# A change to a kernel

A Trainium2 kernel in Tile. Each change is traced through the code before it is run; then its result is given, and at the end why.

## The inputs

From the reference program:

~~~python
D_MODEL = 1024
BATCH = 1
SEQ = 256
DEPTH = 2
GRID_W = 64
WIN_H_MAX = 8
WIN_W = 16
COL_BLOCK = 16
COL_SLAB = 32
NA_HEADS = 8
NA_HEAD_DIM = 64
NA_WIDTH = NA_HEADS * NA_HEAD_DIM
GLA_HEADS = 4
GLA_DK = 64
GLA_DV = 128
GLA_QK_WIDTH = GLA_HEADS * GLA_DK
GLA_V_WIDTH = GLA_HEADS * GLA_DV
GLA_GATE_RANK = 16
GLA_TAU = 16.0
GLA_CHUNK = 64
MIX_WIDTH = NA_WIDTH + GLA_V_WIDTH
IN_SPLITS = (NA_WIDTH, NA_WIDTH, NA_WIDTH,
             GLA_QK_WIDTH, GLA_QK_WIDTH,
             GLA_V_WIDTH, GLA_V_WIDTH,
             GLA_GATE_RANK, GLA_GATE_RANK)
IN_WIDTH = sum(IN_SPLITS)
D_FF = 2816
EPS = 1e-6
NEG_INF = -1e30
D_MIX = D_MODEL
HEAD_DIM = 64
FOX_WIDTH = D_MIX // 4
DIL_WIDTH = D_MIX // 4
HGRN_WIDTH = D_MIX // 2
FOX_HEADS = FOX_WIDTH // HEAD_DIM
DIL_HEADS = DIL_WIDTH // HEAD_DIM
HGRN_EXPAND = 128
HGRN_HEADS = HGRN_WIDTH // HGRN_EXPAND
HGRN_VDIM = HGRN_WIDTH // HGRN_HEADS
HGRN_FDIM = HGRN_HEADS * HGRN_EXPAND
HGRN_CHUNK = 64
Q_BLOCK = 128
def setup_inputs(seed=0):
    out = dict(first_inputs(seed))
    for name, value in second_inputs(seed + 1).items():
        if name != "x":
            out[name + "_2"] = value
    return out
def setup_inputs(seed=0):
    import zlib
    import numpy as np
    out = dict(_drawn_inputs(seed))
    spreads = {}
    factors = {'ffn1_norm': 3.252,
     'na_gain': 2.78,
     'b_gate_f': 3.546,
     'b_gate_b': 3.711,
     'gla_gain': 5.325,
     'ffn2_norm': 5.462,
     'ffn1_norm_2': 4.959,
     'mix_norm_2': 3.894,
     'hgrn_lower_bounds_2': 33.114,
     'hgrn_out_norm_2': 27.297,
     'ffn2_norm_2': 5.774,
     'final_norm_2': 8.327}
    for name, (base, spread) in spreads.items():
        noise = np.random.default_rng([zlib.crc32(name.encode()), seed]).standard_normal(out[name].shape)
        drawn = base * np.exp(spread * noise) if base else spread * noise
        out[name] = jnp.asarray(drawn.astype(out[name].dtype))
    for name, factor in factors.items():
        out[name] = (out[name] * factor).astype(out[name].dtype)
    return out
~~~

## The kernel

This version passes the check below. Parts that the changes do not touch are left out, as marked.

~~~python
import numpy as np
from contextlib import ExitStack
import concourse.bacc as _bacc
import concourse.bass as bass
import concourse.tile as tile
from concourse import mybir
from concourse._compat import with_exitstack
from concourse.bass_utils import run_bass_kernel_spmd as _run
from concourse.masks import make_identity
F32 = mybir.dt.float32
F32R = mybir.dt.float32r
I32 = mybir.dt.int32
AF = mybir.ActivationFunctionType
OP = mybir.AluOpType
AX = mybir.AxisListType
PSUM = bass.MemoryType.PSUM
T, D, F = 256, 1024, 2816
P = 128
# ... lines 19 to 21 left out
NK = D // P
# ... lines 23 to 27 left out
def lay_in(w, seq, rows):
    r = np.concatenate([w[:, a:b] for _, a, b in rows], 1)
    parts = []
# ... lines 31 to 54 left out
ROWS1 = [("code", 3072, 3104), ("nav", 1024, 1536), ("gv", 2048, 2560)]
SEQ1, OFF1, W1 = plan(ROWS1, 3, [0, ("gk", 1792, 2), ("gq", 1536, 2), 1,
                                 *[(n, o, 1, j) for j in range(4) for n, o in (("naq", 0), ("nak", 512))], 2,
                                 ("gate", 2560, 4)])
ROWS2 = [("ff", 768, 772), ("dqk", 772, 1284), ("fdv", 512, 768), ("fdv", 1284, 1540), ("hi", 2564, 3076)]
SEQ2, OFF2, W2 = plan(ROWS2, 4, [("hq", 1540, 4), ("hf", 2052, 4), 0, 1, ("fq", 0, 2), ("fk", 256, 2), 2, 3,
                                 ("gate", 3076, 4)])
# ... lines 62 to 69 stand in the diff
        self.c = c
# ... lines 71 to 73 left out
        self.jobs = []
        self.hilo = {}
        self.raw = {}
        self.loaded = self.split = self.next = self.spawned = 0
    def fire(self, key, delay=0.0):
        self.events[key] = self.now + delay
    def fired(self, key):
        return self.events.get(key, 1e30) <= self.now
# ... lines 82 to 96 stand in the diff
            n = self.jobs[self.split][1]
# ... lines 98 to 105 stand in the diff
        for t in sorted(self.tasks, key=lambda t: t[:2]):
# ... lines 107 to 119 left out
    def run(self):
# ... lines 121 to 123 left out
        while self.next < N or self.tasks:
# ... lines 125 to 128 left out
            if cur is not None:
                if next(cur, cur) is cur:
                    cur = None
                    self.next += 1
                    self.prefetch()
                continue
            later = [t[3] for t in self.tasks]
            later += [self.events[k] for t in self.tasks for k in t[4] if k in self.events]
            if self.next < N:
                later += [self.events[k] for k in self.jobs[self.next][2] if k in self.events]
            later = [x for x in later if x > self.now]
# ... lines 140 to 146 stand in the diff
    for x in r.shape[1:]:
# ... lines 148 to 155 left out
def block(c, ps, hi, lo, x, first, last):
# ... lines 157 to 162 left out
def bank(c, name, tag="ps"):
    return c.ps.tile([P, 512], F32, tag=tag, bufs={"ps": 5, "acc": 3}[tag], name=name)
def t2(c, name, dt=F32):
    return c.wk.tile([P, 512], dt, tag="t2", bufs=5, name=name)
def t1(c, name, dt=F32):
    return c.wk.tile([P, T], dt, tag="t1", bufs=7, name=name)
def hi_lo(c, src, hi, lo):
    c.nc.scalar.activation(hi, src, AF.Copy)
    c.nc.vector.tensor_tensor(lo, src, hi.bitcast(F32), op=OP.subtract)
# ... lines 172 to 185 left out
def token_sums(c, out, parts):
    for i in range(2):
        for j, p in enumerate(parts):
            mm(c, out[:, i:i + 1], p[:, i * P:(i + 1) * P], c.ones, j == 0, j == len(parts) - 1)
def spread(c, r, name):
    pb = bank(c, "psR")
    for i in range(2):
        mm(c, pb[:, i * P:(i + 1) * P], r[:, i:i + 1].to_broadcast([P, P]), c.ident)
    rb = c.wk.tile([P, T], F32, tag="rb", bufs=2, name=name)
    c.nc.vector.tensor_copy(rb, pb[:, :T])
    return rb
class Stage:
    def __init__(self, c, n, gcol):
        self.c, self.n, self.gcol = c, n, gcol
        self.x = self.r = self.rb = None
        self.final = None
    def gain(self, k):
        if self.final is not None:
            return self.c.fprod[:, k:k + 1]
        return self.c.gains[:, self.gcol + k:self.gcol + k + 1]
    def feed(self, k):
# ... lines 207 to 213 stand in the diff
            self.x = two(c)
        xs, g = c.x[:, k], self.gain(k)
# ... lines 216 to 222 stand in the diff
            self.sq = c.wk.tile([P, 2, T], F32, tag="sqs", bufs=1, name="sqs")
        xs = c.x[:, k]
        for j in range(1 if self.final is None else 2):
            s = 1.0 if j == 0 else c.gains[:, self.final + k:self.final + k + 1]
            d = self.sq[:, j] if k == 0 else t1(c, "sq")
            nc.scalar.activation(d, xs, AF.Square, scale=s)
            if k:
                adder.tensor_tensor(self.sq[:, j], self.sq[:, j], d, op=OP.add)
    def norm(self, delay):
        c, nc = self.c, self.c.nc
        yield delay
        ps = bank(c, "psN")
        token_sums(c, ps[:, 0:2], [self.sq[:, 0]])
        if self.final is not None:
            token_sums(c, ps[:, 2:4], [self.sq[:, 1]])
        r = rstd_of(c, ps[:, 0:2], 2, 1.0 / D)
        if self.final is not None:
            r1, ms = r, c.sp.tile([P, 8], F32, tag="ms2", bufs=1, name="ms2")
            nc.vector.tensor_tensor(ms[:, 0:2], ps[:, 2:4], r1[:, 0:2], op=OP.mult)
            nc.vector.tensor_tensor(ms[:, 0:2], ms[:, 0:2], r1[:, 0:2], op=OP.mult)
# ... lines 243 to 252 stand in the diff
                yield 2.0
                g = c.gains[:, self.final + k:self.final + k + 1]
                nc.vector.scalar_tensor_tensor(c.x[:, k], c.x[:, k], g, r1b, op0=OP.mult, op1=OP.mult)
    def group_jobs(self, src, i, done, first, fine=0):
        c = self.c
        ks = range(NK)
        def step(hi, lo):
            ps = bank(c, "acc", "ps" if first and i in (2, 3) else "acc")
            def run(ps, hi, lo, ks):
# ... lines 262 to 293 left out
    def out_jobs(self, srcs, order, rhs, key, scale, after):
# ... lines 295 to 299 left out
        def step(t, hi, lo):
            for j in range(8):
# ... lines 302 to 307 left out
                if b == seen[g][-1]:
                    xs = c.x[:, g]
# ... lines 310 to 316 left out
class Ffn(Stage):
# ... lines 318 to 323 left out
    def spawn(self):
        pass
    def gate(self, n, ps):
# ... lines 327 to 330 left out
        nc.vector.tensor_tensor(t, t, self.rb, op=OP.mult)
        nc.scalar.activation(s, t, AF.Silu)
        c.pool_mark = nc.gpsimd.tensor_tensor(s, s, self.rb, op=OP.mult).ins
        self.s = s
    def up(self, n, ps):
# ... lines 336 to 339 left out
            self.h = c.mp.tile([P, NF, 2 * T], F32R, tag="big", name="hT")
# ... lines 341 to 347 stand in the diff
        c, nc = self.c, self.c.nc
# ... lines 349 to 352 left out
        def chunk(a, b, s, kt, hi, lo):
            w = b - a
            if kt == 0:
                self.acc = [bank(c, "wi", "acc") for i in range(2)]
# ... lines 357 to 384 left out
    def rows(self, a, b, s, acc):
# ... lines 386 to 389 left out
        for i in range(2):
            dst = self.big[:, i * self.W + a:i * self.W + b]
            if (s + i) % 2:
# ... lines 393 to 399 stand in the diff
            yield [(self.n, "r")]
        self.space()
        t = total(c, ps)
        if name == "gate":
            nc.vector.tensor_tensor(t, t, self.rb, op=OP.mult)
            s = self.gate(t, self.cols(self.gate_at + j * T, T))
# ... lines 406 to 412 stand in the diff
            nc.vector.tensor_tensor(t, t, self.rb, op=OP.mult)
            nc.scalar.activation(dst.rearrange("p (j r c) -> p r j c", j=4, r=4),
                                 t.rearrange("p (r j c) -> p r j c", r=4, j=4), AF.Copy, scale=scale)
        elif scale == 1.0:
            nc.vector.tensor_tensor(dst, t, self.rb, op=OP.mult)
            if name == "hq":
# ... lines 419 to 425 stand in the diff
    def cols(self, o, n):
        o += 2 * self.W
        return self.big[:, o:o + n]
    def have(self, *names):
        out = []
        for x in names:
            if x in self.off:
                out += [(self.n, "chunk", s) for s in self.off[x][2]]
# ... lines 434 to 436 left out
    def heads_T(self, name, off, n, dst, scale):
        c, nc = self.c, self.c.nc
        for j0 in range(0, n, 2):
# ... lines 440 to 445 left out
            else:
                nc.scalar.activation(dst[:, j0 * T:(j0 + 2) * T], ps, AF.Copy, scale=scale)
    def to_mixT(self, i, y, f0):
        c = self.c
        pt = bank(c, "psY")
        for h in range(4):
# ... lines 452 to 458 stand in the diff
    def mix_ready(self):
        if self.m is None:
            self.m = two(self.c)
            self.c.dr.fire((self.n, "mix"))
    def exp_ln(self, after):
        if self.table is None:
            with self.c.tc.issue_after(after.ins):
                self.table = self.c.nc.scalar.preload_act_table_set("natural_log_exp_and_others").ins
    def act(self, out, src, func, **kw):
        r = self.c.nc.scalar.activation(out, src, func, **kw)
        if self.table is not None:
            self.c.tc.add_manual_dep(r.ins, self.table.name, mybir.DependencyInfo(
                mybir.DependencyClass.NoSync, mybir.DependencyReason.DATA), reason="table set")
    def turned(self, ys):
# ... lines 473 to 479 stand in the diff
                for i in range(2):
# ... lines 481 to 487 stand in the diff
        self.exp_ln(nc.scalar.activation(e, z, AF.Abs))
        self.act(e, e, AF.Exp, scale=-1.0)
        self.act(e, e, AF.Ln, bias=1.0)
        nc.vector.scalar_tensor_tensor(out, z, 0.0, e, op0=OP.min, op1=OP.subtract)
    def cumulate(self, C, u0, g):
        c, nc = self.c, self.c.nc
        for u in range(2):
            for i in range(2):
                nc.vector.tensor_tensor_scan(C[:, u0 + u, i, 1:], g[:, u * T + i * P:u * T + (i + 1) * P], c.zeros, 0.0,
                                             OP.add, OP.add)
    LEVELS = (5, 6, 4, 3, 2, 1, 0, 7)
    def elements(self, differences, finish, free):
        dr = self.c.dr
        last = None
        for k, m in enumerate(self.LEVELS + (None,)):
            if k >= free:
                yield [(self.n, "done", self.LEVELS[k - free])]
            if m is not None:
# ... lines 506 to 514 stand in the diff
        dirs = ((0, 1),) if causal else ((0, 1), (1, 0))
# ... lines 516 to 521 left out
        for m in order:
# ... lines 523 to 526 left out
            half = causal and m in (5, 4, 3, 2, 1, 0)
            w = 32 if half else 64
            for g in range(2):
# ... lines 530 to 560 left out
                else:
                    mask = masks[:, (4, 3, 2, 1, 0, None, 5).index(m)].unsqueeze(1).to_broadcast([P, 4, 64])
                    if half:
# ... lines 564 to 567 left out
                if m == 0:
                    for b in range(2):
                        q = slice(b * 64, b * 64 + 64)
                        nc.vector.tensor_copy(at[q, :, 2 * g:2 * g + 2, q], mg[g][q])
# ... lines 572 to 578 stand in the diff
            ps = bank(c, "psO")
            cross = [(n, si) for n, (si, ti) in enumerate(dirs) if ti == i]
# ... lines 581 to 591 left out
    def head_norm(self, i, ps):
        c, nc = self.c, self.c.nc
        sq = t2(c, "sq")
# ... lines 595 to 637 left out
class Mixer1(Mixer):
# ... lines 639 to 645 left out
    def spawn(self):
        dr = self.c.dr
        self.before_values = [(self.n, "na")]
        dr.spawn(self.gla(), 0)
        dr.spawn(self.na(), 1)
        dr.spawn(self.slabs(), -2)
# ... lines 652 to 656 left out
    def place(self, name, j):
        o, scale = {"gk": (0, 1.0), "gq": (512, 0.125), "naq": (1024, 0.125), "nak": (2048, 1.0)}[name]
        return self.cols(o + j * T, T), scale, name == "naq"
    def prepare(self):
# ... lines 661 to 667 stand in the diff
            src = bass.AP(tensor=rp.tensor, offset=(l * 8 + h) * 465 + 4 * 31 - 16, ap=[[31, 7], [0, 16], [1, 64]])
# ... lines 669 to 671 left out
        for h in range(8):
            for r in range(4):
                base = sk[h, 3 - r, 0, 15:63]
                src = bass.AP(tensor=base.tensor, offset=base.offset, ap=[[63, 16], [1024, 4], [1, 48]])
                p0 = (h % 2) * 64 + r * 16
# ... lines 677 to 683 stand in the diff
                                        b0[:, :, :, x0:x0 + 32].rearrange("p a w k -> p (a w) k"),
                                        c.nam[:, j].unsqueeze(1).to_broadcast([P, 16, 32]), op=OP.add)
        c.dr.fire((self.n, "prep"))
    def gla(self):
        c, nc = self.c, self.c.nc
        yield self.have("code") + [(self.n, "prep")]
# ... lines 690 to 693 left out
        ps = bank(c, "psC")
# ... lines 695 to 701 stand in the diff
            for u in range(2):
                mm(c, z[:, u * T:(u + 1) * T], self.wg[:, (2 * j + u) * P:(2 * j + u + 1) * P], ct)
# ... lines 704 to 712 left out
        def differences(m):
# ... lines 714 to 743 left out
        c.dr.spawn(self.elements(differences, finish, 4), -2)
        yield from self.linear_attention(side(0), side(1), ((0, 2), (1, 3)), c.mk, False, "gv", 5120)
    def slabs(self):
# ... lines 747 to 749 left out
        for j in range(4):
            c0 = min(max(16 * j - 8, 0), 32)
            for r in range(4):
# ... lines 753 to 759 stand in the diff
        qT, kT = self.cols(1024, 1024), self.cols(2048, 1024)
        Vs = self.cols(3072, 2048).rearrange("p (j n) -> p j n", j=4)
        PTs = []
        def scores(hp):
            ps = bank(c, "psS")
            for h in range(2):
                hs = slice(h * 64, h * 64 + 64)
# ... lines 767 to 771 left out
            S = c.wk.tile([P, 512], F32, tag="na", bufs=4, name="S")
            Sv = S.rearrange("p (j k) -> p j k", j=4)
            nc.vector.tensor_tensor(Sv, ps.rearrange("p (j k) -> p j k", j=4),
                                    self.B[:, :, hp].rearrange("p j w k -> p j (w k)"), op=OP.add)
# ... lines 776 to 781 left out
            nc.vector.tensor_tensor(Sv, Sv, sm.unsqueeze(2).to_broadcast([P, 4, P]), op=OP.mult)
            PTs.append(S)
# ... lines 784 to 796 stand in the diff
            ps = bank(c, "psN")
# ... lines 798 to 802 left out
                           PTs[hp][:, j * P + h * 64:j * P + h * 64 + 64])
# ... lines 804 to 814 stand in the diff
            y = PTs[2 * p + 1]
            for q in range(2):
                g = c.cg[:, l * 4 + 2 * p + q:l * 4 + 2 * p + q + 1]
                qs = slice(q * T, q * T + T)
                nc.vector.scalar_tensor_tensor(y[:, qs], po[p][:, qs], g, rnb, op0=OP.mult, op1=OP.mult)
# ... lines 820 to 826 stand in the diff
# ... lines 827 to 831 left out
    def spawn(self):
        dr = self.c.dr
        dr.spawn(self.hgrn(), 0)
        dr.spawn(self.attention(), 1)
# ... lines 836 to 845 left out
    def prepare(self):
# ... lines 847 to 853 stand in the diff
# ... lines 854 to 857 left out
        def per_head(x, j):
            return x[:, 2 * j:2 * j + 2].unsqueeze(2).to_broadcast([P, 2, T])
# ... lines 860 to 862 left out
        for j in range(2):
# ... lines 864 to 866 left out
            last = nc.scalar.activation(e, z, AF.Abs)
# ... lines 868 to 904 left out
        def parts(x, m):
# ... lines 906 to 908 left out
        def differences(m):
# ... lines 910 to 912 left out
            if m == 7:
                k0, q1 = slice(0, 8, 2), slice(1, 8, 2)
# ... lines 915 to 936 left out
    def attention(self):
# ... lines 938 to 947 left out
        for i in range(2):
            v = self.proj(i, "dqk").rearrange("p (h d) -> p h d", h=8)
            x1, x2 = v[:, :, 0:8], v[:, :, 8:16]
            cb = c.cs[:, 0, i].unsqueeze(1).to_broadcast([P, 8, 8])
            sb = c.cs[:, 1, i].unsqueeze(1).to_broadcast([P, 8, 8])
            rt = t2(c, "rope")
            r = [rt[:, j * 64:(j + 1) * 64].rearrange("p (h d) -> p h d", h=8) for j in range(4)]
            for dst, x, y in ((r[0], x1, cb), (r[1], x2, sb), (r[2], x2, cb), (r[3], x1, sb)):
# ... lines 956 to 966 stand in the diff
            ps = bank(c, "psS")
            i = min(n, 1)
            heads = [(0, 0), (0, 1), (1, 0), (1, 1)] if n == 0 else [(n - 1, 0), (n - 1, 1)]
            nh = len(heads)
# ... lines 971 to 990 left out
            E = c.wk.tile([P, 512], F32, tag="na", bufs=4, name="E")
# ... lines 992 to 1001 left out
        def values(hpar, n, E, heads, sm):
# ... lines 1003 to 1005 left out
            for j, (kind, hp) in enumerate(heads):
                pos = kind * 4 + 2 * hp + hpar
# ... lines 1008 to 1013 left out
            nc.vector.tensor_tensor(y[:, g0:g0 + nh], po[:, :nh * 64].rearrange("p (h d) -> p h d", d=64),
                                    sm[:, :nh].unsqueeze(2).to_broadcast([P, nh, 64]), op=OP.mult)
        units = [(hpar, n) for n in range(3) for hpar in range(2)]
        live = {}
        for k in range(len(units) + 2):
# ... lines 1019 to 1022 left out
            if 0 <= k - 1 < len(units):
# ... lines 1024 to 1040 stand in the diff
    yield 20.0
    cm = c.cp.tile([P, 1792], F32R, tag="bias", name="M2")
    c.m0 = [cm[:, 0:512], cm[:, 512:1024]]
# ... lines 1044 to 1071 stand in the diff
    for i in range(2):
        nc.vector.tensor_scalar(ang[:, i], fr, pf[:, i:i + 1], None, op0=OP.mult)
    big = float(3 << 22)
    nc.vector.tensor_scalar(k, ang, float(1 / (2 * np.pi)), big, op0=OP.mult, op1=OP.add)
    nc.vector.tensor_scalar(k, k, big, None, op0=OP.subtract)
    for x in PI2:
        nc.vector.scalar_tensor_tensor(ang, k, -x, ang, op0=OP.mult, op1=OP.add)
    nc.vector.tensor_scalar(ang, ang, 3.1415925, -3.1415925, op0=OP.min, op1=OP.max)
    with c.tc.issue_after(c.dr.mark):
        nc.scalar.activation(c.cs[:, 1], ang, AF.Sin)
        nc.scalar.activation(ang, ang, AF.Abs)
        nc.vector.tensor_scalar(ang, ang, -1.0, float(np.pi / 2), op0=OP.mult, op1=OP.add)
        nc.scalar.activation(c.cs[:, 0], ang, AF.Sin)
    c.dr.fire("set2")
# ... lines 1086 to 1092 stand in the diff
    nc.vector.tensor_tensor(w, u, v, op=OP.add)
    nc.vector.reciprocal(w, w)
    nc.vector.tensor_tensor(u, u, w, op=OP.mult)
    nc.vector.tensor_tensor(v, v, w, op=OP.mult)
    nc.vector.tensor_tensor(v, u, v, op=OP.add)
    nc.vector.tensor_tensor(v, v, u, op=OP.subtract)
    nc.vector.tensor_scalar(v, v, 0.0, 1.0 - 1e-6, op0=OP.max, op1=OP.min)
    nc.vector.tensor_scalar(u, v, -1.0, 1.0, op0=OP.mult, op1=OP.add)
# ... lines 1101 to 1105 left out
    nc.vector.tensor_tensor(v, v, small, op=OP.add)
    c.oml, c.lnl, c.lnoml = u, v, w
class Final:
    def __init__(self, c, gcol):
        self.c, self.gcol = c, gcol
    def feed(self, k):
        c, nc = self.c, self.c.nc
        if k == 0:
            self.sq = t1(c, "fsq")
# ... lines 1115 to 1134 stand in the diff
    nc = c.nc = tc.nc
    c.tc, c.a, c.out = tc, a, out
    c.cp = ctx.enter_context(tc.tile_pool(name="cp", bufs=1))
    c.mp = ctx.enter_context(tc.tile_pool(name="mp", bufs=1))
    c.wp = ctx.enter_context(tc.tile_pool(name="wp", bufs=4))
    c.wk = ctx.enter_context(tc.tile_pool(name="wk", bufs=2))
    c.sp = ctx.enter_context(tc.tile_pool(name="sp", bufs=4))
# ... lines 1142 to 1151 stand in the diff
    nc.gpsimd.memset(c.nhalf, -0.5)
    c.ones = c.cp.tile([P, 1], F32, tag="ones", name="ones")
# ... lines 1154 to 1164 stand in the diff
             "final": lambda n, s: Final(c, FCOL[s[1]])}
    made = [kinds[s[0]](n, s) for n, s in enumerate(stages)]
    for n in range(len(stages) - 1):
        if stages[n][0] == "final":
            nxt, f = made[n + 1], FCOL[stages[n][1]]
            nxt.final = f
            c.fprod = c.cp.tile([P, NK], F32, tag="fprod", name="fprod")
            nc.vector.tensor_tensor(c.fprod, c.gains[:, f:f + NK], c.gains[:, nxt.gcol:nxt.gcol + NK], op=OP.mult)
            made[n] = nxt
# ... lines 1174 to 1193 left out
    for n, s in enumerate(stages):
        first = len(dr.jobs)
        if s[0] == "ffn":
            made[n].add_jobs(a[f"gu_{s[2]}{s[1]}"][s[3]], a[f"wd_{s[2]}{s[1]}"][s[3]], after(n))
        elif s[0] == "mix":
            made[n].add_jobs(s[2], after(n))
        else:
            continue
        src, w, keys, step = dr.jobs[first]
        def begin(hi, lo, n=n, step=step):
            r = step(hi, lo)
# ... lines 1205 to 1221 stand in the diff
          [t for l in range(2) for t in (("ffn", 1, b, l), ("mix", b, l), ("ffn", 2, b, l))] + [("final", b)]]
NORMS = [(b, w, l) for b in (1, 2) for l in range(2) for w in (1, "m", 2)]
GCOL = {n: 8 * j for j, n in enumerate(NORMS)}
FCOL = {b: 8 * (len(NORMS) + b - 1) for b in (1, 2)}
def layout(v):
    a = {}
    a["x"] = np.ascontiguousarray(v["x"].reshape(T, NK, P).transpose(2, 1, 0))
# ... lines 1229 to 1244 left out
    wg = np.zeros((2, 33, 512), np.float32)
# ... lines 1246 to 1274 left out
~~~

## The check

Each version is built for the chip and then run in the instruction-level simulator with its race detector on. The run must end, and the outputs must be finite and agree with the reference within bounds. A version can fail by a data race, a semaphore race, a deadlock, NaN or inf, wrong values, a read of memory that it has not written, or a refusal by the build. The simulator fills memory that was never written with NaN and refuses most reads of bytes that still belong to an earlier tile. Tile gives a tile its slot at its first write; tiles of one tag take their slots in the order in which the code first writes them, while other ready work may be reordered; a deadlock over slots is found when the kernel is built. The race detector takes semaphore waits and drains, with what follows from them, as order. Queue order serves between TensorE's matmuls and transposes, except in the row-tile case below; on another engine it does not order a compute instruction's write after an earlier compute instruction's read, whatever the distance. It also counts as data races, when nothing orders them, two engines on one PSUM bank and 32-partition quadrant, reads included; two matmuls from different row tiles of one tiling mode into one bank and quadrant; and two Pool instructions in which different Q7 cores both read or both write the same 16 partitions, the cores being counted from each operand's start partition. A wait on an engine's compute instruction covers its earlier compute instructions. Most reads of SBUF or PSUM bytes last written under another tensor's name are refused, padding included.

## Change 1, to the kernel above

~~~diff
--- before.py
+++ after.py
@@ -62,8 +62,13 @@
 ORDER_DOWN = [(g, f) for g in range(8) for f in range(NF)]
 EARLY = 3
 FINE = 2
+WARM = 4
 ORDER_OUT = [(g, f) for fs in (range(7), [7]) for g in range(EARLY) for f in fs] + \
     [(g, f) for g in range(EARLY, 8) for f in range(8)]
+WAIT = {"x": 1.4, "squares": 3.0, "rms": 1.6, "r": 0.5, "h": 2.0, "chunk": 1.2, "gated": 1.5, "group": 1.6,
+        "attended": 1.5, "heads": 4.5, "oT": 1.0, "level": 3.0, "differences": 2.1, "A": 1.2, "code": 0.7,
+        "slabs": 6.0, "nak": 0.0, "na": 1.8, "na_squares": 1.2, "na_rms": 2.4, "na_out": 4.0, "rope": 4.0,
+        "turned": 0.8, "attention": 1.8}
 class Driver:
     BUFS, AHEAD, RAW = 4, 2, 4
     def __init__(self, c):
@@ -82,15 +87,21 @@
     def spawn(self, gen, prio=0):
         self.spawned += 1
         self.tasks.append([prio, self.spawned, gen, self.now, ()])
-    def load(self, upto):
-        c, nc = self.c, self.c.nc
+    def load(self, upto, half=None):
+        c, nc = self.c, self.c.nc
+        if half in (0, 1):
+            if half == 0:
+                self.raw[0] = c.wp.tile([P, 1024], F32, tag="raw", bufs=self.RAW, name="raw")
+                self.loaded = 1
+            s = slice(half * 512, half * 512 + 512)
+            nc.sync.dma_start(self.raw[0][:, s], self.jobs[0][0][:, s])
         while self.loaded < min(len(self.jobs), upto):
             src, n = self.jobs[self.loaded][:2]
             r = c.wp.tile([P, 1024], F32, tag="raw", bufs=self.RAW, name="raw")
             nc.sync.dma_start(r[:, :n], src)
             self.raw[self.loaded] = r
             self.loaded += 1
-    def prefetch(self, upto=None):
+    def prefetch(self, upto=None, parts=1):
         c, nc = self.c, self.c.nc
         while self.split < min(len(self.jobs), upto or self.next + 1 + self.AHEAD):
             self.load(self.split + self.RAW)
@@ -98,8 +109,10 @@
             r = self.raw.pop(self.split)
             hi = c.wp.tile([P, 1024], F32R, tag="whi", bufs=self.BUFS, name="whi")
             lo = c.wp.tile([P, 1024], F32R, tag="wlo", bufs=self.BUFS, name="wlo")
-            self.mark = nc.scalar.activation(hi[:, :n], r[:, :n], AF.Copy).ins
-            nc.vector.tensor_tensor(lo[:, :n], r[:, :n], hi[:, :n].bitcast(F32), op=OP.subtract)
+            for j in range(parts):
+                s = slice(j * n // parts, (j + 1) * n // parts)
+                self.mark = nc.scalar.activation(hi[:, s], r[:, s], AF.Copy).ins
+                self.mark_v = nc.vector.tensor_tensor(lo[:, s], r[:, s], hi[:, s].bitcast(F32), op=OP.subtract).ins
             self.hilo[self.split] = hi, lo
             self.split += 1
     def run_task(self):
@@ -140,7 +153,9 @@
             assert later, "nothing can go on"
             self.now = min(later)
 class Ctx:
-    pass
+    pool_mark = None
+    def later(self):
+        return self.tc.issue_after(self.pool_mark) if self.pool_mark else ExitStack()
 def mm(c, out, l, r, start=True, stop=True):
     c.nc.tensor.matmul(out, l, r, start=start, stop=stop)
     n = 1
@@ -207,7 +222,7 @@
         self.feed_parts(k)
         self.feed_squares(k, self.c.nc.gpsimd)
         if k == NK - 1:
-            self.c.dr.spawn(self.norm(3.0), -3)
+            self.c.dr.spawn(self.norm(WAIT["squares"]), -3)
     def feed_parts(self, k):
         c, nc = self.c, self.c.nc
         if self.x is None:
@@ -216,7 +231,7 @@
         h = self.x[:, k, :T]
         nc.scalar.activation(h, xs, AF.Copy, scale=g)
         nc.vector.scalar_tensor_tensor(self.x[:, k, T:], xs, g, h.bitcast(F32), op0=OP.mult, op1=OP.subtract)
-        c.dr.fire((self.n, "x", k), 1.4)
+        c.dr.fire((self.n, "x", k), WAIT["x"])
     def feed_squares(self, k, adder):
         c, nc = self.c, self.c.nc
         if k == 0:
@@ -243,10 +258,10 @@
             r = rstd_of(c, ms[:, 0:2], 2, 1.0 / D)
             nc.gpsimd.tensor_tensor(r[:, 0:2], r[:, 0:2], r1[:, 0:2], op=OP.mult)
             yield 1.5
-        yield 1.6
+        yield WAIT["rms"]
         self.r = r
         self.rb = spread(c, r, "rb")
-        c.dr.fire((self.n, "r"), 0.5)
+        c.dr.fire((self.n, "r"), WAIT["r"])
         if self.final is not None:
             r1b = spread(c, r1, "r1b")
             for k in range(NK):
@@ -341,7 +356,7 @@
         t = total(c, ps)
         nc.vector.tensor_tensor(t, t, self.s, op=OP.mult)
         hi_lo(c, t, self.h[:, n, :T], self.h[:, n, T:])
-        c.dr.fire((self.n, "h", n), 2.0)
+        c.dr.fire((self.n, "h", n), WAIT["h"])
 class Mixer(Stage):
     before_values = []
     def in_jobs(self, src, seq, off, W):
@@ -393,7 +408,7 @@
                 nc.vector.tensor_scalar(dst, acc[i][:, :b - a], self.r[:, i:i + 1], None, op0=OP.mult)
             else:
                 nc.scalar.activation(dst, acc[i][:, :b - a], AF.Copy, scale=self.r[:, i:i + 1])
-        c.dr.fire((self.n, "chunk", s), 1.2)
+        c.dr.fire((self.n, "chunk", s), WAIT["chunk"])
     def columns(self, name, j, ps):
         c, nc = self.c, self.c.nc
         if not c.dr.fired((self.n, "r")):
@@ -406,7 +421,7 @@
             yield [(self.n, "oT"), (self.n, "mix")]
             nc.vector.scalar_tensor_tensor(s, self.oT[:, j], self.gate_gain(j), s, op0=OP.mult, op1=OP.mult)
             hi_lo(c, s, self.m[:, 4 + j, :T], self.m[:, 4 + j, T:])
-            c.dr.fire((self.n, "m", 4 + j), 1.5)
+            c.dr.fire((self.n, "m", 4 + j), WAIT["gated"])
             return
         dst, scale, view = self.place(name, j)
         if view:
@@ -419,7 +434,7 @@
                 nc.scalar.activation(dst, dst, AF.Silu)
         else:
             nc.vector.scalar_tensor_tensor(dst, t, scale, self.rb, op0=OP.mult, op1=OP.mult)
-        c.dr.fire((self.n, name, j), 1.6)
+        c.dr.fire((self.n, name, j), WAIT["group"])
     def proj(self, i, name, off=0, n=512):
         o = i * self.W + self.off[name][0] + off
         return self.big[:, o:o + n]
@@ -452,7 +467,7 @@
             tp(c, pt[:, h * P:(h + 1) * P], y[:, h * P:(h + 1) * P])
         hi_lo(c, pt.rearrange("p (h t) -> p h t", h=4), *[self.m[:, f0:f0 + 4, j * T + i * P:j * T + (i + 1) * P]
                                                           for j in range(2)])
-        c.dr.fire((self.n, "m", i), 1.5)
+        c.dr.fire((self.n, "m", i), WAIT["attended"])
     def mix_jobs(self, wo, after):
         self.m = None
         self.out_jobs(wo, ORDER_OUT, lambda f: self.m[:, f], lambda f: [(self.n, "m", i) for i in range(2)] if f < 4 else [(self.n, "m", f)], 1.0, after)
@@ -473,7 +488,7 @@
         c, nc = self.c, self.c.nc
         self.oT = self.cols(self.gate_at - 1024, 1024).rearrange("p (h t) -> p h t", h=4)
         self.mix_ready()
-        yield 2.5
+        yield WAIT["heads"]
         for q in range(2):
             pt = bank(c, "psY")
             for h in range(2):
@@ -481,7 +496,7 @@
                     y = ys[i][:, (2 * q + h) * P:(2 * q + h + 1) * P]
                     tp(c, pt[:, h * T + i * P:h * T + (i + 1) * P], y)
             nc.scalar.activation(self.oT[:, 2 * q:2 * q + 2], pt.rearrange("p (h t) -> p h t", h=2), AF.Copy)
-        c.dr.fire((self.n, "oT"), 1.0)
+        c.dr.fire((self.n, "oT"), WAIT["oT"])
     def log_sigmoid(self, z, n, out):
         c, nc = self.c, self.c.nc
         e = t2(c, "ls_e")[:, :n]
@@ -506,9 +521,9 @@
                 differences(m)
             if last is not None:
                 finish(last)
-                dr.fire((self.n, "level", last), 3.0)
+                dr.fire((self.n, "level", last), WAIT["level"])
             last = m
-            yield 2.1
+            yield WAIT["differences"]
     def linear_attention(self, KL, QL, groups, masks, causal, vname, at_y):
         c, nc = self.c, self.c.nc
         order = [None, *self.LEVELS]
@@ -572,7 +587,7 @@
             if m is not None:
                 c.dr.fire((self.n, "done", m))
         yield self.have(vname) + self.before_values
-        yield 1.2
+        yield WAIT["A"]
         ys = []
         where = {h: 2 * g + j for g in range(2) for j, h in enumerate(groups[g])}
         for i in range(2):
@@ -661,7 +676,8 @@
         c, nc, a, l = self.c, self.c.nc, self.c.a, self.l
         yield ["set1"]
         self.wg = c.cp.tile([33, 512], F32, tag="wgate", name="wgate")
-        nc.gpsimd.dma_start(self.wg, a["wgate"][l])
+        with c.later():
+            nc.gpsimd.dma_start(self.wg, a["wgate"][l])
         rp = a["rpb"]
         sk = c.drp.tile([8, 7, 16, 64], F32, tag="skew", bufs=1, name="skew")
         for h in range(8):
@@ -677,7 +693,7 @@
                 nc.sync.dma_start(b0[p0:p0 + 16, h // 2], src)
                 yield 1.0
         self.B = c.cp.tile([P, 4, 4, 4, 32], F32, tag="bias", name="bias")
-        with c.tc.issue_after(c.pool_mark) if c.pool_mark else ExitStack():
+        with c.later():
             for j in range(4):
                 x0 = (16, 8, 8, 0)[j]
                 nc.gpsimd.tensor_tensor(self.B[:, j].rearrange("p a w k -> p (a w) k"),
@@ -695,7 +711,7 @@
         for i in range(2):
             tp(c, ps[:32, i * P:(i + 1) * P], self.proj(i, "code", 0, 32))
         nc.vector.tensor_copy(ct[:32], ps[:32, :T])
-        yield 0.7
+        yield WAIT["code"]
         G = []
         for j in range(2):
             z = bank(c, "psZ")
@@ -753,7 +769,7 @@
                 p0 = (r % 2) * 64 + c0
                 nc.sync.dma_start(Vs[r * 32:(r + 1) * 32, j],
                                                             self.proj(r // 2, "nav")[p0:p0 + 32])
-        c.dr.fire((self.n, "slabs"), 6.0)
+        c.dr.fire((self.n, "slabs"), WAIT["slabs"])
     def na(self):
         c, nc, l = self.c, self.c.nc, self.l
         yield [(self.n, "prep"), (self.n, "naq", 0)]
@@ -784,13 +800,14 @@
         for k in range(6):
             if k < 4:
                 yield [(self.n, "naq", k), (self.n, "nak", k)]
+                yield WAIT["nak"]
                 scores(k)
             if k >= 2:
                 pt = bank(c, "psP")
                 for j in range(4):
                     tp(c, pt[:, j * P:(j + 1) * P], PTs[k - 2][:, j * P:(j + 1) * P])
                 nc.scalar.activation(PTs[k - 2], pt, AF.Copy)
-            yield 1.8
+            yield WAIT["na"]
         yield [(self.n, "slabs")]
         po = []
         for p in range(2):
@@ -804,11 +821,11 @@
             nc.scalar.activation(PTs[2 * p], ps, AF.Square)
             po.append(ps)
         c.dr.fire((self.n, "na"))
-        yield 1.2
+        yield WAIT["na_squares"]
         nss = bank(c, "nss")
         token_sums(c, nss, [PTs[hp & 2][:, (hp & 1) * T:(hp & 1) * T + T] for hp in range(4)])
         rn = rstd_of(c, nss[:, 0:2], 2, 1.0 / 512)
-        yield 1.6
+        yield WAIT["na_rms"]
         rnb = spread(c, rn, "rnb")
         self.mix_ready()
         for p in range(2):
@@ -820,7 +837,7 @@
             hi_lo(c, y.rearrange("p (f t) -> p f t", f=2), self.m[:, 2 * p:2 * p + 2, :T],
                   self.m[:, 2 * p:2 * p + 2, T:])
         for i in range(2):
-            c.dr.fire((self.n, "m", i), 4.0)
+            c.dr.fire((self.n, "m", i), WAIT["na_out"])
 class Mixer2(Mixer):
     gate_at = 6144
     groups = {"hf": 4, "hq": 4, "fq": 2, "fk": 2}
@@ -847,7 +864,8 @@
         c, nc, a, l = self.c, self.c.nc, self.c.a, self.l
         yield ["set2"]
         self.fb = c.sp.tile([P, 4], F32, tag="fb", bufs=1, name="fb")
-        nc.gpsimd.dma_start(self.fb, a["foxb"][l:l + 1, :].to_broadcast([P, 4]))
+        with c.later():
+            nc.gpsimd.dma_start(self.fb, a["foxb"][l:l + 1, :].to_broadcast([P, 4]))
         c.dr.fire((self.n, "prep"))
     def hgrn(self):
         c, nc, l = self.c, self.c.nc, self.l
@@ -956,11 +974,11 @@
                 nc.vector.tensor_tensor(dst, x, y, op=OP.mult)
             nc.vector.tensor_tensor(x1, r[0], r[1], op=OP.subtract)
             nc.vector.tensor_tensor(x2, r[2], r[3], op=OP.add)
-        yield 4.0
+        yield WAIT["rope"]
         self.heads_T("dqk", 0, 2, dqT, 0.125)
         self.heads_T("dqk", 256, 2, dkT, 1.0)
         yield self.have("fq", "fk")
-        yield 0.8
+        yield WAIT["turned"]
         qs, ks = (fqT, dqT), (fkT, dkT)
         def scores(hpar, n):
             hs = slice(hpar * 64, hpar * 64 + 64)
@@ -1024,17 +1042,18 @@
                 turn(live[k - 1][0])
             if k >= 2:
                 values(*units[k - 2], *live.pop(k - 2))
-            yield 1.8
+            yield WAIT["attention"]
         self.mix_ready()
         for i in range(2):
             self.to_mixT(i, self.proj(i, "dqk"), 0)
 def setup1(c):
     nc, a = c.nc, c.a
     yield 20.0
-    c.mk = c.cp.tile([P, 7, 64], I32, tag="mk", name="mk1")
-    nc.gpsimd.dma_start(c.mk, a["mk1"])
-    c.nam = c.cp.tile([P, 4, 32], F32, tag="nam", name="nam")
-    nc.gpsimd.dma_start(c.nam, a["nam"])
+    with c.later():
+        c.mk = c.cp.tile([P, 7, 64], I32, tag="mk", name="mk1")
+        nc.gpsimd.dma_start(c.mk, a["mk1"])
+        c.nam = c.cp.tile([P, 4, 32], F32, tag="nam", name="nam")
+        nc.gpsimd.dma_start(c.nam, a["nam"])
     c.dr.fire("set1")
 def setup2(c):
     nc, a = c.nc, c.a
@@ -1044,28 +1063,35 @@
     c.mf = cm[:, 1024:1280]
     c.md = [cm[:, 1280:1536], cm[:, 1536:1792]]
     raw = c.wk.tile([P, 1024], F32, tag="kq", bufs=5, name="rawm")
-    nc.gpsimd.dma_start(raw, a["cmask"])
+    with c.later():
+        nc.gpsimd.dma_start(raw, a["cmask"])
     yield 4.0
     with c.tc.issue_after(c.dr.mark):
         hi_lo(c, raw[:, :512], *c.m0)
         nc.scalar.activation(c.mf, raw[:, 512:768], AF.Copy)
         hi_lo(c, raw[:, 768:], *c.md)
     c.mk = c.cp.tile([P, 7, 64], I32, tag="mk", name="mk2")
-    nc.gpsimd.dma_start(c.mk, a["mk2"])
+    with c.later():
+        nc.gpsimd.dma_start(c.mk, a["mk2"])
     c.identr = c.cp.tile([P, P], F32R, tag="nam", name="identr")
     with c.tc.issue_after(c.dr.mark):
         nc.scalar.activation(c.identr, c.ident, AF.Copy)
     c.tri = c.cp.tile([P, T], F32, tag="tri", name="tri")
-    nc.gpsimd.dma_start(c.tri, a["ntri"])
+    with c.later():
+        nc.gpsimd.dma_start(c.tri, a["ntri"])
     pi = c.sp.tile([P, 2], I32, tag="posi", bufs=1, name="posi")
-    nc.gpsimd.dma_start(pi, a["pos"].rearrange("(i p) -> p i", p=P), allow_slow_non_contiguous=True)
+    with c.later():
+        nc.gpsimd.dma_start(pi, a["pos"].rearrange("(i p) -> p i", p=P), allow_slow_non_contiguous=True)
     fr = c.sp.tile([P, 8], F32, tag="freq", bufs=1, name="freq")
-    nc.gpsimd.dma_start(fr, a["freq"].to_broadcast([P, 8]))
+    with c.later():
+        nc.gpsimd.dma_start(fr, a["freq"].to_broadcast([P, 8]))
     c.lb = c.cp.tile([P, 4, 4], F32, tag="lb", name="lb")
-    nc.gpsimd.dma_start(c.lb[:, 0:2], a["hlb"])
-    yield 10.0
+    with c.later():
+        nc.gpsimd.dma_start(c.lb[:, 0:2], a["hlb"])
+    yield 30.0
     pf = c.sp.tile([P, 2], F32, tag="posf", bufs=1, name="posf")
-    nc.vector.tensor_copy(pf, pi)
+    with c.tc.issue_after(c.dr.mark_v):
+        nc.vector.tensor_copy(pf, pi)
     ang = c.sp.tile([P, 2, 8], F32, tag="ang", bufs=1, name="ang")
     k = c.sp.tile([P, 2, 8], F32, tag="angk", bufs=1, name="angk")
     c.cs = c.cp.tile([P, 2, 2, 8], F32, tag="cs", name="cs")
@@ -1086,7 +1112,8 @@
 def bounds(c, act):
     nc, lb = c.nc, c.lb
     u, v, w, small = [lb[:, j] for j in range(4)]
-    nc.vector.tensor_tensor(w, u, v, op=OP.max)
+    with c.tc.issue_after(c.dr.mark_v):
+        nc.vector.tensor_tensor(w, u, v, op=OP.max)
     nc.vector.tensor_tensor(u, u, w, op=OP.subtract)
     nc.vector.tensor_tensor(v, v, w, op=OP.subtract)
     act(lb[:, 0:2], lb[:, 0:2], AF.Exp)
@@ -1115,20 +1142,23 @@
         xs = c.x[:, k]
         d = self.sq if k == 0 else t1(c, "sq")
         nc.scalar.activation(d, xs, AF.Square)
-        if k:
-            nc.vector.tensor_tensor(self.sq, self.sq, d, op=OP.add)
         nc.scalar.activation(xs, xs, AF.Copy, scale=c.gains[:, self.gcol + k:self.gcol + k + 1])
         if k < NK - 1:
+            if k:
+                nc.vector.tensor_tensor(self.sq, self.sq, d, op=OP.add)
             return
         ps, pb = bank(c, "psF"), bank(c, "psG")
-        token_sums(c, ps, [self.sq])
+        token_sums(c, ps, [self.sq, d])
         r = rstd_of(c, ps[:, 0:2], 2, 1.0 / D)
         for i in range(2):
             mm(c, pb[:, i * P:(i + 1) * P], r[:, i:i + 1].to_broadcast([P, P]), c.ident)
-        for e, q, a, b in ((nc.vector, nc.sync, 0, 4), (nc.vector, nc.scalar, 4, 8)):
-            xs = c.x[:, a:b]
-            e.tensor_tensor(xs, xs, pb[:, :T].unsqueeze(1).to_broadcast([P, b - a, T]), op=OP.mult)
-            q.dma_start(c.out[:, a:b], xs)
+        rb = t1(c, "rb")
+        nc.scalar.activation(rb, pb[:, :T], AF.Copy)
+        for e, q, a in ((nc.vector, nc.sync, 0), (nc.gpsimd, nc.scalar, 6), (nc.vector, nc.sync, 2),
+                        (nc.vector, nc.scalar, 4)):
+            xs = c.x[:, a:a + 2]
+            e.tensor_tensor(xs, xs, rb.unsqueeze(1).to_broadcast([P, 2, T]), op=OP.mult)
+            q.dma_start(c.out[:, a:a + 2], xs)
 @with_exitstack
 def body(ctx: ExitStack, tc: tile.TileContext, a, out, stages=None):
     c = Ctx()
@@ -1142,10 +1172,11 @@
     c.ps = ctx.enter_context(tc.tile_pool(name="ps", bufs=8, space=PSUM))
     c.drp = ctx.enter_context(tc.tile_pool(name="dr", bufs=1, space=bass.MemoryType.DRAM))
     c.gains = c.cp.tile([P, a["gains"].shape[1]], F32, tag="gains", name="gains")
-    nc.sync.dma_start(c.gains, a["gains"])
     c.cg = c.cp.tile([P, a["cgain"].shape[1]], F32, tag="cgain", name="cgain")
     nc.gpsimd.dma_start(c.cg, a["cgain"])
     c.x = c.mp.tile([P, NK, T], F32, tag="x", name="x")
+    nc.sync.dma_start(c.x[:, 0], a["x"][:, 0])
+    nc.sync.dma_start(c.gains, a["gains"])
     c.ident = c.cp.tile([P, P], F32, tag="ident", name="ident")
     make_identity(nc, c.ident)
     c.nhalf = c.cp.tile([P, 8], F32, tag="nhalf", name="nhalf")
@@ -1154,11 +1185,12 @@
     nc.gpsimd.memset(c.ones, 1.0)
     zero = c.cp.tile([P, 1], F32, tag="zero", name="zero")
     nc.gpsimd.memset(zero, 0.0)
-    c.pool_mark = None
     c.zeros = zero.to_broadcast([P, P])
     warm = c.cp.tile([P, 1], F32, tag="warm", name="warm")
     nc.scalar.activation(warm, zero, AF.Silu)
     dr = c.dr = Driver(c)
+    for k in range(WARM):
+        nc.tensor.matmul(bank(c, "warm")[:, :T], c.zeros, zero.to_broadcast([P, T]), start=True, stop=True)
     stages = stages or STAGES
     kinds = {"ffn": lambda n, s: Ffn(c, n, GCOL[(s[2], s[1], s[3])]),
              "mix": lambda n, s: (Mixer1 if s[1] == 1 else Mixer2)(c, n, GCOL[(s[1], "m", s[2])]),
@@ -1205,17 +1237,17 @@
             enter(n)
             return r
         dr.jobs[first] = (src, w, keys, begin)
-    for k in range(0, NK, 2):
-        nc.sync.dma_start(c.x[:, k:k + 2], a["x"][:, k:k + 2])
-        dr.load((1, 1, 2, 3)[k // 2])
-    for k in range(2):
-        made[0].feed_parts(k)
-    dr.prefetch(1)
-    for k in range(2, NK):
+    for n, (k0, k1) in enumerate(((0, 1), (1, 2), (2, 4), (4, 6), (6, 8))):
+        if n:
+            nc.sync.dma_start(c.x[:, k0:k1], a["x"][:, k0:k1])
+        dr.load((0, 0, 1, 2, 3)[n], n)
+    made[0].feed_parts(0)
+    dr.prefetch(1, 2)
+    for k in range(1, NK):
         made[0].feed_parts(k)
     dr.prefetch(2)
     for k in range(NK):
-        made[0].feed_squares(k, nc.vector)
+        made[0].feed_squares(k, nc.gpsimd)
     dr.spawn(made[0].norm(6.0), -3)
     dr.run()
 STAGES = [s for b in (1, 2) for s in
~~~

### Trace

1. The hunks, in order.
- Constants: `WARM = 4` and the `WAIT` table. All values repeat the old literals except `heads` 2.5→4.5, `na_rms` 1.6→2.4 and a new `nak` of 0.0.
- `load(upto, half)`: may fetch job 0 into `self.raw[0]` (tag `raw`, 4 slots) as two 512-column DMAs.
- `prefetch(upto, parts)`: splits `hi`/`lo` in parts and records `mark_v`.
- `Ctx.pool_mark` becomes a class default, and `later()` is added.
- Pool-queue DMAs for `wgate`, `fb`, `mk`, `nam`, `rawm`, `tri`, `posi`, `freq` and `lb` go under `c.later()`.
- `setup2`: wait 10→30; the `pf` copy, and the first max of `bounds`, are placed after `mark_v`.
- `Final.feed`: the last square is summed by TensorE, `rb` goes into tag `t1`, and the output is four pairs on Vector and Pool.
- `body`: `x[:, 0]` is loaded before `gains`; four warm matmuls; a new start order; first squares added on Pool.

2. Is job 0 loaded once and whole? `x[:, 0]` is already issued.
- n=0: `load(0, 0)` makes the tile, sets `loaded = 1` and writes columns 0:512; the loop `1 < 0` does not run.
- n=1: x row 1, then `load(0, 1)` writes 512:1024.
- n=2: x rows 2:4, `load(1, 2)`: half 2 is outside `(0, 1)` and `1 < 1` fails.
- n=3 loads job 1; n=4 loads job 2.
- `prefetch(1, 2)` calls `load(4)`, which loads job 3: four raw tiles in four slots.
- `prefetch(2)` calls `load(5)` only after `raw.pop(0)` and both parts of job 0 have been traced, so the fifth tile can take the first slot.

The width of job 0 is set in left-out lines of `group_jobs`. With 1024, the parts are 0:512 and 512:1024, each covered by one DMA. A smaller width would make the second slice wrong; the tile of `[P, 1024]` and NK × 128 = 1024 fit the full width, but the printed lines do not prove it.

3. Are `x` and `gains` written before they are read? `feed_parts(0)` reads `c.x[:, 0]` and a gain column. Both DMAs are traced in `body` ahead of it. Rows 1, 2:4, 4:6 and 6:8 are traced in the loop before any `feed_parts`. The slices are disjoint, and the loop skips row 0 with `if n:`, so nothing is loaded twice. This place is closed.

4. Are the warm matmuls legal? The stationary operand is `c.zeros`, `[128, 128]` with step 0; the moving one is `zero.to_broadcast([P, T])`, `[128, 256]`; the output is 256 fp32 = 1024 bytes, inside a 2 KiB bank. `zero` was filled by `nc.gpsimd.memset(zero, 0.0)` under that name. `c.ps` and `c.zeros` exist by then. The four tiles take four of the five `ps` slots, and their only access is the matmul. A later tile in such a slot starts its own group; the Trainium skill's PSUM page states that a `first_mm` matmul clears the written bits of the bank's written quadrants and overwrites. No stale sum survives, and no other engine reads these tiles. The stationary broadcast has the same form as `r[:, i:i + 1].to_broadcast([P, P])`. A moving operand with step 0 is an ordinary element step along the partition.

5. Can `c.later()` close a cycle? `pool_mark` is set in `Ffn.gate` to a Pool multiply traced earlier; each wrapped DMA is traced afterwards. The edge therefore always leads from a later instruction to an earlier one. The multiply needs `t`, `s` and `self.rb`, all traced before it, and none of the new DMA targets. Before any gate has run, the class default gives `None`, so an empty `ExitStack` is used. Removing `c.pool_mark = None` from `body` leaves the name defined. The edge carries no synchronisation, and the data waits of `wgate`, `mk` and the rest still come from tile accesses. No cycle arises from these edges.

6. `mark_v`: is it set before `setup2` and `bounds` read it? `prefetch(1, 2)` sets it before `dr.run()`, and a generator body only runs inside `run`. Its engine is Vector, that of `tensor_copy(pf, pi)` and of the max. It again points backward.

7. Does the 30 in `setup2` expose a reader? `c.dr.fire("set2")` stays at the end, and `Mixer2.prepare` starts with `yield ["set2"]`. `posi`, `freq` and `lb` sit in tags of their own in the printed lines. `rawm` (tag `kq`) is finished before this yield. The delay lengthens no hold on a rotating slot.

8. Do the longer waits hold slots that others need? In `na`, `po` keeps two of five `ps` banks over 1.2 + 2.4 instead of 1.2 + 1.6. Then `spread` takes one bank and the multiplications release both. `nss` is read by `rstd_of` traced just after it, so its last printed access precedes the yield. Three banks remain for the other tasks, of whose printed users `psY` and `psR` trace write and read together. `turned` keeps `ys` for 4.5; what those tiles are is in left-out lines. Interleaving does change, so a slot cycle through hidden tags cannot be excluded, but no printed tile acquires a new hold across another's first write.

9. `yield WAIT["nak"]` gives 0.0. The handling of a yielded number is left out. A task due at `now` is ready, and a numeric delay is the form `yield 1.8` already has. It remains a small uncertainty.

10. `Final.feed`.
- k=0: `self.sq` is written by Square, then `xs` is scaled and no add follows.
- k=3: `d` is squared, `xs` scaled, `d` added.
- k=7: no add; `token_sums(c, ps, [self.sq, d])` gives, for column i, start with `sq` and stop with `d`.

Eight squares are counted once each: k=0 to 6 in `sq`, k=7 in `d`. Column 1's first matmul clears the bank's bits, yet column 0's group is complete, so its data stay.

11. The `t1` slots at the end: `fsq`, seven `sq` tiles, then `rb`, nine over seven slots. Each `sq` of k=1 to 6 is released by its add. When `rb` is written, `fsq` and the last `d` are at most still held, and both have their last reads before `rb` in the code. There is no slot cycle.

12. The output: `rb` is written by ScalarE from `pb`, so the Pool multiply has only SBUF operands, as Pool's lack of PSUM access requires. The pairs start at 0, 6, 2 and 4, covering rows 0 to 7 once. Each is multiplied in place and then stored; that order comes from the tile's dependencies. The Pool instruction uses all partitions from 0, so each core keeps to its own sixteen.

13. First squares on Pool: `self.sq[:, j]` is written by ScalarE at k=0, then added with `d` in SBUF, as `Stage.feed` does elsewhere. Legal, and the sum order is unchanged.

14. Weighing: no fault follows from the printed lines. The riskiest new access is the half load of job 0, covered by the 0:512 and 512:1024 writes before the matching parts; next are the shifted waits among hidden slot users. The forecast is a pass.

Verdict before the run: it passes the check (chance of passing: 80 in 100).

### Result

The version passed the check.

## Why change 1 passed

A near version read memory that it had not written, or went out of bounds:

~~~text
RuntimeError: Attempt to read data for sbuf tensor gains_75 (id: 6) accessed memory that's uninitialized
~~~

From that version to this one (the hunks that bear on the fault; 24 others are left out):

~~~diff
--- before.py
+++ after.py
@@ -1169,4 +1176,6 @@
     nc.gpsimd.dma_start(c.cg, a["cgain"])
     c.x = c.mp.tile([P, NK, T], F32, tag="x", name="x")
+    nc.sync.dma_start(c.x[:, 0], a["x"][:, 0])
+    nc.sync.dma_start(c.gains, a["gains"])
     c.ident = c.cp.tile([P, P], F32, tag="ident", name="ident")
     make_identity(nc, c.ident)
@@ -1230,7 +1239,6 @@
         dr.jobs[first] = (src, w, keys, begin)
     for n, (k0, k1) in enumerate(((0, 1), (1, 2), (2, 4), (4, 6), (6, 8))):
-        nc.sync.dma_start(c.x[:, k0:k1], a["x"][:, k0:k1])
-        if n == 0:
-            nc.sync.dma_start(c.gains, a["gains"])
+        if n:
+            nc.sync.dma_start(c.x[:, k0:k1], a["x"][:, k0:k1])
         dr.load((0, 0, 1, 2, 3)[n], n)
     made[0].feed_parts(0)
~~~

The place most exposed was the first load of `c.gains`. Its earliest reader is not a `feed_parts` call. Where a final stage is followed by another stage, `body` runs `nc.vector.tensor_tensor(c.fprod, c.gains[:, f:f + NK], c.gains[:, nxt.gcol:nxt.gcol + NK], op=OP.mult)` while the stages are being made. `STAGES` puts `("final", 1)` before the second half, so this branch runs once.

Here `nc.sync.dma_start(c.gains, a["gains"])` stands just after the load of `c.x[:, 0]`, well ahead of that multiply. Tile therefore sees a write followed by a read and makes the multiply wait.

The near version issued the gains load inside the start loop, under `if n == 0:`, which is traced after the `fprod` multiply. The multiply then had no earlier writer to wait for. The message says that a read of `gains_75` met uninitialized memory; it does not name the instruction, but the multiply is the likely one, being the printed read that came before the load.

The deciding rule is that Tile derives dependencies from the order of the accesses in the code; the message confirms only the uninitialized read. The `if n:` in the loop keeps row 0 of `x` from being loaded twice.

On a chip. No chip run of this version is shown, and a pass in the simulator leaves that open.

The trace in hindsight. Step 3 decided the matter by placing both loads "ahead" of `feed_parts(0)`, which is true, but it stopped at that reader. The earlier one, the `fprod` multiply, appears nowhere in the trace, so the real risk closed without being tested. The ranking in step 14 named the half load of job 0 instead.

The pass settles, for the simulator, the doubts about job 0's width (step 2), the slot users in left-out lines (step 8) and the yield of 0.0 (step 9). Those three rested partly on lines not printed.

Recounted: four raw tiles in four slots, nine `t1` tiles over seven slots, and rows 0 to 7 stored once all hold.

To carry over. When a load is moved later in a Tile kernel, list every reader of that tile in code order, including set-up arithmetic such as a product of gains made while stages are built, and check that the load precedes the first of them.
